# A change to a kernel

A Trainium2 kernel in raw Bass. Each change is traced through the code before it is run; then its result is given, and at the end why.

## The inputs

From the reference program:

~~~python
D_MODEL = 1024
BATCH = 1
SEQ = 512
DEPTH = 1
HEAD_DIM = 64
SB_HEADS = 8
SB_WIDTH = SB_HEADS * HEAD_DIM
RW_HEADS = 8
RW_WIDTH = RW_HEADS * HEAD_DIM
DECAY_LORA = 64
ICLR_LORA = 64
GATE_LORA = 160
N_BRANCHES = 2
SHIFT_WIDTH = 3 * RW_WIDTH + DECAY_LORA + ICLR_LORA + GATE_LORA
IN_COLS = 3 * SB_WIDTH + SHIFT_WIDTH + N_BRANCHES * D_MODEL
N_GROUPS = 4
EXPERTS_PER_GROUP = 8
N_EXPERTS = N_GROUPS * EXPERTS_PER_GROUP
TOP_K_IN_GROUP = 2
D_EXPERT = 512
Q_BLOCK = 128
NORM_EPS = 1e-6
GN_EPS = 64e-5
L2_EPS = 1e-12
kernel_name = 'hybrid_stickbreak_rwkv7_hmoe_block'
_drawn_inputs = setup_inputs
def setup_inputs(seed: int = 0) -> dict:
    key = jax.random.key(seed)
    ks = jax.random.split(key, 32)
    f32 = jnp.float32
    L = DEPTH
    def nrm(k, shape, scale):
        return jax.random.normal(k, shape, f32) * scale
    return {
        'x': nrm(ks[0], (BATCH, SEQ, D_MODEL), 1.0),
        'c': nrm(ks[1], (BATCH, D_MODEL), 1.0),
        'w_mod': nrm(ks[2], (L, D_MODEL, 6 * D_MODEL), 0.5 * D_MODEL ** -0.5),
        'b_mod': nrm(ks[3], (L, 6 * D_MODEL), 0.01),
        'norm_gains': 1.0 + nrm(ks[4], (L, 4, D_MODEL), 0.02),
        'w_in': nrm(ks[5], (L, D_MODEL, IN_COLS), D_MODEL ** -0.5),
        'gate_bias': nrm(ks[6], (L, N_BRANCHES * D_MODEL), 0.01),
        'shift_mu': jax.random.uniform(ks[7], (L, SHIFT_WIDTH), f32),
        'w0': nrm(ks[8], (L, RW_WIDTH), 0.5),
        'w_decay_up': nrm(ks[9], (L, DECAY_LORA, RW_WIDTH), 0.5 * DECAY_LORA ** -0.5),
        'a0': nrm(ks[10], (L, RW_WIDTH), 0.1),
        'w_iclr_up': nrm(ks[11], (L, ICLR_LORA, RW_WIDTH), ICLR_LORA ** -0.5),
        'w_gate_up': nrm(ks[12], (L, GATE_LORA, RW_WIDTH), GATE_LORA ** -0.5),
        'k_k': 0.85 + nrm(ks[13], (L, RW_WIDTH), 0.05),
        'k_a': 1.0 + nrm(ks[14], (L, RW_WIDTH), 0.05),
        'r_k': nrm(ks[15], (L, RW_HEADS, HEAD_DIM), 0.1),
        'lnx_w': 1.0 + nrm(ks[16], (L, RW_WIDTH), 0.02),
        'lnx_b': nrm(ks[17], (L, RW_WIDTH), 0.01),
        'w_o_sb': nrm(ks[18], (L, SB_WIDTH, D_MODEL), SB_WIDTH ** -0.5),
        'w_o_rw': nrm(ks[19], (L, RW_WIDTH, D_MODEL), RW_WIDTH ** -0.5),
        'w_out': nrm(ks[20], (L, D_MODEL, D_MODEL), D_MODEL ** -0.5),
        'w_group': nrm(ks[21], (L, D_MODEL, N_GROUPS), D_MODEL ** -0.5),
        'w_router': nrm(ks[22], (L, D_MODEL, N_EXPERTS), D_MODEL ** -0.5),
        'w_up1': nrm(ks[23], (L, N_EXPERTS, D_MODEL, D_EXPERT), D_MODEL ** -0.5),
        'w_up3': nrm(ks[24], (L, N_EXPERTS, D_MODEL, D_EXPERT), D_MODEL ** -0.5),
        'w_down': nrm(ks[25], (L, N_EXPERTS, D_EXPERT, D_MODEL), D_EXPERT ** -0.5),
    }
def setup_inputs(seed=0):
    import zlib
    import numpy as np
    out = dict(_drawn_inputs(seed))
    spreads = {}
    factors = {'gate_bias': 7.372, 'k_k': 4.407, 'lnx_w': 3.122, 'lnx_b': 8.0}
    for name, (base, spread) in spreads.items():
        noise = np.random.default_rng([zlib.crc32(name.encode()), seed]).standard_normal(out[name].shape)
        drawn = base * np.exp(spread * noise) if base else spread * noise
        out[name] = __import__('jax').numpy.asarray(drawn.astype(out[name].dtype))
    for name, factor in factors.items():
        out[name] = (out[name] * factor).astype(out[name].dtype)
    return out
~~~

## The kernel

This version passes the check below. Parts that the changes do not touch are left out, as marked.

~~~python
from contextlib import ExitStack
import numpy as np
import concourse.bass as bass
from concourse import mybir
F32 = mybir.dt.float32
F32R = mybir.dt.float32r
I32 = mybir.dt.int32
ALU = mybir.AluOpType
ACT = mybir.ActivationFunctionType
AX = mybir.AxisListType.X
P = 128
T = 512
D = 1024
KD = D // P
NT = T // P
# ... lines 16 to 20 left out
NCH = T // C
# ... lines 22 to 25 left out
NSET = 3
LOOPED = 30
MAXO = 18
LAST = LOOPED + MAXO
MAXB = LAST + E - LOOPED
# ... lines 31 to 39 left out
WID = [T - P * j for j in range(NT)]
ZW = 1280
_widths = [("ident", 128), ("ones", 128), ("eps", 4), ("ntri", 128), ("nones", 128), ("blk", 128), ("before", 128),
# ... lines 43 to 54 left out
_pw = _rows + [("c", 8), ("bmod", 16), ("g0", 8), ("silc", 8), ("omka", 4), ("A1", 8), ("SH1", 8), ("ss", 16), ("rs", 16),
# ... lines 56 to 62 left out
def constants():
# ... lines 64 to 69 left out
    put("ident", p == q)
# ... lines 71 to 74 left out
    put("before", p < q)
# ... lines 76 to 87 left out
    put("dest", np.concatenate([p + P * np.arange(4)[None, :] + T * ch - NOWHERE for ch in range(2)], 1))
    put("slot", p % CAP + CAP * np.array([[0, 1, 2, LAST, LAST + 1]]))
    put("eps", np.broadcast_to(np.array([[1e-6, 64e-5, 1.0, 0.0]]), (P, 4)))
    return m
def build(nc, x, c, w_mod, b_mod, gains, w_in, gate_bias, shift_mu, w0, w_decay_up, a0, w_iclr_up, w_gate_up,
# ... lines 93 to 95 left out
    with ctx:
# ... lines 97 to 100 left out
        h2_dram = nc.dram_tensor("h2_rows", [T, D], F32, kind="Internal").ap()
# ... lines 102 to 105 left out
        with (nc.sbuf_tensor("results", [P, D], F32R) as yo, nc.sbuf_tensor("key_rows", [P, 2, T], F32) as key_rows,
              nc.sbuf_tensor("key_diagonals", [P, 2, NT, P], F32) as key_diag):
            pass
        h_lo_first = sb("h_lower_first", [P, 6, T], F32R)
        with (nc.sbuf_tensor("w_upper", [P, 3, KD, P], F32R) as w_hi, nc.sbuf_tensor("h_lower_last", [P, 2, T], F32R) as h_lo_last,
              nc.sbuf_tensor("w_lower1", [P, 4096], F32R) as w_lo1, nc.sbuf_tensor("w_lower2", [P, 4096], F32R) as w_lo2,
              nc.sbuf_tensor("between0", [P, 6 * 2048], F32), nc.sbuf_tensor("wo1_lower", [P, KD, T], F32R) as wo1_lower,
              nc.sbuf_tensor("between1", [P, 7 * 2048], F32), nc.sbuf_tensor("h_upper", [P, KD, T], F32R) as h_hi):
            pass
        with nc.sbuf_tensor("m_lower", [P, KD, T], F32R) as m_lower:
            pass
        with (nc.sbuf_tensor("over0", [P, 4096], F32), nc.sbuf_tensor("wo0_lower", [P, KD, 512], F32R) as wo0_lower,
              nc.sbuf_tensor("over1", [P, 4096 + 1024], F32), nc.sbuf_tensor("m_upper0", [P, 6, 512], F32R) as m_upper0,
              nc.sbuf_tensor("over2", [P, 7 * 2048], F32), nc.sbuf_tensor("wo0_upper0", [P, 4, 512], F32R) as wo0_upper0,
              nc.sbuf_tensor("over3", [P, 2048], F32), nc.sbuf_tensor("wo0_upper1", [P, 4, 512], F32R) as wo0_upper1,
              nc.sbuf_tensor("over4", [P, 2048], F32), nc.sbuf_tensor("m_upper1", [P, 2, 512], F32R) as m_upper1,
              nc.sbuf_tensor("over5", [P, 3072], F32), nc.sbuf_tensor("wo1_upper", [P, KD, 512], F32R) as wo1_upper):
            pass
        with (nc.sbuf_tensor("on0", [P, 3 * 4096 + 2 * 2048], F32), nc.sbuf_tensor("orw_upper0", [P, 2, D], F32R) as orw_upper0,
              nc.sbuf_tensor("on1", [P, 5 * 2048], F32), nc.sbuf_tensor("orw_upper1", [P, 2, D], F32R) as orw_upper1,
              nc.sbuf_tensor("on2", [P, 2048], F32), nc.sbuf_tensor("y_lower", [P, FT, T], F32R) as y_lo,
              nc.sbuf_tensor("on3", [P, 3 * 2048], F32), nc.sbuf_tensor("orw_lower1", [P, 2, D], F32R) as orw_lower1):
            pass
        ring = sb("ring", [P, 3, 4096])
        with nc.sbuf_tensor("below", [P, 10 * 2048], F32), nc.sbuf_tensor("sp_parts", [P, 4, ZW], F32R) as sp_parts:
            pass
        with nc.sbuf_tensor("under_back", [P, 12 * 2048 + 512], F32), nc.sbuf_tensor("back", [P, NSET, T], F32R) as back:
            pass
        arena = sb("arena", [P, 17, 2048])
        hT = arena[:, 15:17, :].rearrange("p a (k t) -> p (a k) t", t=T)
        tri_r = sb("tri_r", [P, 2, P], F32R)
        prow = sb("prow", [NROW, P])
        raw = sb("raw", [P, 2, T + 1])
# ... lines 139 to 148 left out
        ps = ctx.enter_context(nc.psum_tensor("ps", [P, 8, 512], F32))
# ... lines 150 to 153 left out
        def V(name, i=None, n=1):
            a, w = PAR[name]
            return par[:, a:a + w] if i is None else par[:, a + i:a + i + n]
        def S(i, n=1):
# ... lines 158 to 196 left out
        h_first = S(3, 2).rearrange("p (k t) -> p k t", t=T)
# ... lines 198 to 203 left out
        osb = raw[:, :, 1:T + 1]
# ... lines 205 to 212 left out
        acc = x1
        x1_rows = [S(i)[:, 0:D] for i in (0, 1, 15, 16)]
        route2 = ST[:, :, :].rearrange("p b n -> p (b n)")
        key, w_slot, w_now, std2 = route2[:, 0:2 * NT], route2[:, 8:8 + MAXB], route2[:, 64:64 + NSET], route2[:, 72:72 + NT]
        slot_key = route2[:, 80:80 + NSET]
        selw = SAs[:, :, :].rearrange("p b n -> p (b n)")[:, 0:2 * NT * MAXB].rearrange("p (c t b) -> p c t b", c=2, t=NT)
        def two_banks(a):
            return a.rearrange("p (h n) -> p h n", h=2)
        def whole(t):
            return ps[:, FIN_BANK[t]:FIN_BANK[t] + 2, :]
# ... lines 223 to 240 left out
        act_link, dve_link = sem("act_link"), sem("dve_link")
# ... lines 242 to 274 left out
        register_pass = sem("register_pass")
        y_done, rstd1, x1_ready, rstd2, x1T_done, x1T_evac = (sem(n) for n in (
            "y_done", "rstd1", "x1_ready", "rstd2", "x1T_done", "x1T_evac"))
        half_squared = sem("half_squared")
        h2_moved, table_ready = sem("h2_moved"), sem("table_ready")
        logit_done, gsum_ready, oh_ready, rank_done, factor_ready, table_done, route_ready = (sem(n) for n in (
            "logit_done", "gsum_ready", "oh_ready", "rank_done", "factor_ready", "table_done", "route_ready"))
        w_in_sem = [[sem(f"expert_w{m}_in{u}") for m in range(3)] for u in range(NSET)]
        up_half = sem("up_half")
        zeroed, idx_link = sem("zeroed"), sem("idx_link")
        w_now_ready, back_step = sem("w_now_ready"), sem("back_step")
        back_done, back_added, yo_upper, x1_back = (sem(n) for n in (
            "back_done", "back_added", "yo_upper", "x1_back"))
        hg_done, hg_ready, up_done, sil_ready, hid_ready, ht_done, ht_ready, down_done, yo_ready = (sem(n) for n in (
            "hg_done", "hg_ready", "up_done", "sil_ready", "hid_ready", "ht_done", "ht_ready", "down_done", "yo_ready"))
# ... lines 290 to 295 stand in the diff
        N_SMALL = 1
        FILL_ATT = 2
        X_BANK = (0, 1, 2, 3, 4, 3, 5, 6)
        LATE_BANK = (2, 3, 4, 5, 2, 3, 2, 3)
        GRAM_FILL = (1, 2)
        GR_PART = 6
        GN_BANK = (0, 1, 6, 7, 4, 5, 0, 1)
        HP_BANK = (0, 1, 6, 7)
        wv = w_in.rearrange("o (k p) n -> p (o k) n", k=KD)
        mv = w_mod.rearrange("o (p k) n -> p (o k) n", k=KD)
        def win(a, n):
            return wv[:, :, a:a + n], KD * n
        mod = [(mv[:, :, 512 * j:512 * j + 512], 4096) for j in range(12)]
        wo = w_out.rearrange("o (k p) n -> p (o k) n", p=P)
        gate_q = [win(COL_GATE + 256 * j, 256) for j in range(8)]
# ... lines 311 to 323 left out
        before = {}
        for n, sl in enumerate(slot_of):
            shared = {1: (1, 3, 4), 3: (1, 3), 4: (1, 4)}.get(sl, (sl,))
            before[n] = max([i for i in range(n) if slot_of[i] in shared], default=None)
# ... lines 328 to 393 left out
        def _(sp):
            sp.wait_ge(params_in, 16 * N_SMALL)
            for n, (name, src, width, sl) in enumerate(chunk_table):
                if before[n] is not None:
                    s, v = used_by(before[n])
# ... lines 399 to 439 left out
            sp.wait_ge(h2_moved, 16 * NT)
# ... lines 441 to 464 left out
            with sp.Else():
                sp.nop()
            sp.nop()
            again = sp.value_load(nblk_i[0:1, 20:21], min_val=LOOPED // NSET - 1, max_val=(LOOPED + MAXO) // NSET - 1)
            for u in range(E - LOOPED):
                sp.wait_ge(up_half, NSET * again + (u + 1))
                sp.sem_inc(register_pass, 1)
                load_expert(sp, u, 0, LOOPED + u)
                sp.wait_ge(up_done, NSET * again + (u + 1))
                sp.sem_inc(register_pass, 1)
                load_expert(sp, u, 1, LOOPED + u)
                sp.wait_ge(down_done, NSET * again + (u + 1))
                sp.sem_inc(register_pass, 1)
                load_expert(sp, u, 2, LOOPED + u)
            sp.wait_ge(up_done, NSET * again + NSET)
# ... lines 480 to 489 stand in the diff
                pool.wait_ge(h_rounded, k + 1)
                nc.gpsimd.tensor_tensor(h_lo[k], h_first[:, k, :], h_hi[:, k, :].bitcast(F32), ALU.subtract).then_inc(h_split[0], 1)
            pool.wait_ge(pa_done, N_RW + 6 * FT)
            for k in range(KD):
                nc.gpsimd.tensor_tensor(hT[:, k, :], h_hi[:, k, :].bitcast(F32), h_lo[k].bitcast(F32), ALU.add).then_inc(h_split[0], 1)
            def diag(buf, ready):
                for j in range(NT):
                    v = buf[:, OFF[j]:OFF[j] + P]
                    last = nc.gpsimd.affine_select(out=v, in_=v, compare_op=ALU.is_gt, fill=0.0, base=0,
                                                   pattern=[[1, P]], channel_multiplier=-1)
                last.then_inc(ready, 1)
            for p in range(NH // 2):
                for i in range(2):
                    pool.wait_ge(sp_ready, 2 * p + i + 1)
                    diag(e_buf[i], sp_masked)
# ... lines 505 to 530 left out
            pool.wait_ge(h2_moved, 16 * NT)
            pool.wait_ge(table_ready, 1)
            def gather_rows(u, index):
                nc.gpsimd.indirect_dma_start(
                    out=hrow[u], out_offset=None, in_=h2_dram, in_offset=bass.IndirectOffsetOnAxis(ap=index, axis=0),
                    bounds_check=T - 1, oob_is_err=False).then_inc(hrow_in[u], 16)
# ... lines 537 to 539 left out
            again = pool.value_load(nblk_i[0:1, 20:21], min_val=LOOPED // NSET - 1, max_val=(LOOPED + MAXO) // NSET - 1)
            pool.wait_ge(x1T_done, NT + 1)
            nc.gpsimd.memset(S(3), 0.0)
            nc.gpsimd.memset(S(4), 0.0).then_inc(zeroed, 1)
            pool.wait_ge(table_ready, 2)
            nc.gpsimd.tensor_copy(w_now, w_slot[:, 0:NSET]).then_inc(w_now_ready, NSET)
            with pool.Fori(0, again) as it:
                for u in range(NSET):
                    pool.wait_ge(hg_done, NSET * it + (u + 1))
                    nc.gpsimd.tensor_copy(idx_now[:, u:u + 1], idx_i[:, bass.ds(NSET * it + (NSET + u), 1)]).then_inc(idx_link, 1)
                    pool.wait_ge(idx_link, NSET * it + (u + 1))
                    pool.sem_inc(register_pass, 1)
                    gather_rows(u, idx_now[:, u:u + 1])
                    pool.wait_ge(yo_ready, NSET * it + (u + 1))
                    nc.gpsimd.tensor_copy(w_now[:, u:u + 1], w_slot[:, bass.ds(NSET * it + (NSET + u), 1)]).then_inc(w_now_ready, 1)
            for u in range(E - LOOPED):
# ... lines 556 to 563 stand in the diff
        def _(act):
            links = [0]
            def link(ins):
                links[0] += 1
                ins.then_inc(act_link, 1)
                act.wait_ge(act_link, links[0])
            A = nc.scalar.activation
            act.dma_start(V("c"), c.rearrange("o (p k) -> p (o k)", k=KD)).then_inc(params_in, 16)
            act.dma_start(cst[:, 0:NEARLY], consts[:, 0:NEARLY]).then_inc(consts_in, 16)
            act.dma_start(xin[:, :, :], x.rearrange("o (t p) n -> p (o t) n", p=P)).then_inc(x_in, 16)
            act.wait_ge(params_in, 16 * N_SMALL)
            link(A(V("silc"), V("c"), ACT.Sigmoid))
            act.dma_start(erow[0:2 * KD, :], b_mod[0:1, 0:2 * D].rearrange("o (f p) -> (o f) p", p=P)).then_inc(rows_in, 16)
            act.dma_start(erow[2 * KD:3 * KD, :], gains[0, 0:1, :].rearrange("g (f p) -> (g f) p", p=P)).then_inc(rows_in, 16)
            act.wait_ge(prow_zero, 1)
# ... lines 579 to 591 left out
            nc.scalar.preload_act_table_set("natural_log_exp_and_others")
# ... lines 593 to 595 left out
            link(A(V("ss", 0, 4), V("ss", 0, 4), ACT.Ln, scale=1.0 / D, bias=eps_rms))
            A(V("rs", 8, 4), V("ss", 0, 4), ACT.Exp, scale=-0.5).then_inc(rstd0, 1)
            act.wait_ge(mod_done, 1)
            def weight_upper(n):
# ... lines 600 to 603 left out
                A(upper(n), chunk(name, KD)[:, ks, cols], ACT.Copy).then_inc(w_rounded, 1)
            weight_upper(0)
            weight_upper(1)
            for k in range(KD):
# ... lines 608 to 610 left out
                if k % 2 == 0:
                    act.wait_ge(xT_done, k + 1)
                    A(h_first[:, k, :], ps[:, X_BANK[k], :], ACT.Identity, scale=V("A1", k), bias=V("SH1", k)).then_inc(xT_even, 1)
# ... lines 614 to 616 left out
                A(h_hi[:, k, :], h_first[:, k, :], ACT.Copy).then_inc(h_rounded, 1)
            g = 0
            def evac(dst, func, **kw):
                nonlocal g
                act.wait_ge(pa_done, g + 1)
                bank = ps[:, g % 6, 0:T]
# ... lines 623 to 626 left out
            for n in range(N_RW):
                if n >= 2:
                    act.wait_ge(shifted, n - 1)
                evac(raw[0:32 if n == 2 else P, n % 2, 1:T + 1], ACT.Copy)
# ... lines 631 to 640 left out
            for f in range(FT):
                evac(S4(s_g)[:, f, :], ACT.Copy)
            act.wait_ge(cum_ready, 1)
            A(S(s_P), S(s_cum), ACT.Exp, scale=-DECAY)
            A(S(s_Pi), S(s_cum), ACT.Exp, scale=DECAY)
            A(S(s_sig), S(s_sig), ACT.Exp, scale=-DECAY).then_inc(exps_ready, 1)
# ... lines 647 to 649 left out
            A(S(s_kk2), S(s_kk2), ACT.Exp, scale=-0.5).then_inc(rn_ready, 1)
            for f in range(FT):
                weight_upper(N_RW + 4 + f)
                evac(S4(s_q)[:, f, :], ACT.Copy, scale=HD ** -0.5)
            for f in range(FT):
                weight_upper(N_RW + 8 + f)
                evac(S4(s_ka)[:, f, :], ACT.Copy)
            act.wait_ge(tok_src, 1)
            for t in range(NT):
                evac(S4(s_va)[:, t, :], ACT.Copy)
            for n in range(0, 3 * NCH, 2):
# ... lines 661 to 663 left out
                A(dst[0:64, cc, :, :], src[:, :, 0:64], ACT.Copy)
                A(dst[64:128, cc, :, :], src[:, :, 64:128], ACT.Copy).then_inc(tr_act, 1)
            act.wait_ge(lora_in, 16 * 5)
            A(tri_r[:, 0, :], K("ntri"), ACT.Copy)
            A(tri_r[:, 1, :], K("nones"), ACT.Copy).then_inc(lora_tri, 1)
            nc.scalar.preload_act_table_set("natural_log_exp_and_others")
            def log_term(h):
# ... lines 671 to 675 left out
                link(A(l_buf[i], l_buf[i], ACT.Exp, scale=-1.0))
                A(l_buf[i], l_buf[i], ACT.Ln, bias=one).then_inc(log_ready, 1)
            def round_term(h):
                act.wait_ge(sp_masked, h + 1)
                A(sp_hi[h % 2], e_buf[h % 2], ACT.Copy).then_inc(sp_rounded, 1)
# ... lines 681 to 686 left out
            def values_out(p):
                act.wait_ge(av_all, 2 * p + 2)
                A(S4(s_q)[:, p, :], ps[:, 6, :], ACT.Copy).then_inc(ysb_ready, 1)
# ... lines 690 to 702 left out
            for place in (s_X, s_W):
                A(S(place).rearrange("p (g t) -> p g t", t=C), eyeb, ACT.Copy).then_inc(eye_copied, 1)
# ... lines 705 to 708 left out
            def w_out_of_psum(n):
# ... lines 710 to 714 left out
                A(by_parity(chk[s_W][:, n % FT]), ps[:, 0:2, 0:256].rearrange("p h (c t) -> p h c t", t=C),
                  ACT.Copy).then_inc(invw_evac, 1)
            def swap_halves(f):
                act.wait_ge(gram_evac, 3 * f + 1)
                turned = lambda i, a: by_parity(chk[i][a:a + HD, f])[:, 1 - f % 2]
                A(turned(s_XT, HD), turned(s_W, 0), ACT.Copy)
                A(turned(s_XT, 0), turned(s_W, HD), ACT.Copy).then_inc(invt_swap, 1)
            def output_evac(n):
# ... lines 723 to 725 left out
                A(osb[:, n % 2, :], ps[:, 2 + n % 2, :], ACT.Copy).then_inc(osb_evac, 1)
# ... lines 727 to 738 left out
            for b in range(4):
                act.wait_ge(hp_done, 2 * (b // 2) + 2)
                for f0 in range(2):
                    first = 4 * (b // 2) + (b + f0) % 2
                    A(tok[s_H][:, first:first + 3:2, f0::2, :],
                      ps[:, HP_BANK[b], :].rearrange("p (c f d) -> p c f d", c=2, f=FT)[:, :, f0::2, :],
                      ACT.Copy).then_inc(hp_evac, 1)
            act.wait_ge(modc_turned, 1)
            A(shift_row, ps[:, 3, P:P + NG + E], ACT.Copy)
            link(A(prow[0:32, :], ps[0:32, 3, 0:P], ACT.Copy))
# ... lines 749 to 752 left out
            for cc in range(NCH):
# ... lines 754 to 756 left out
                A(SAs[:, cc % 2, :].rearrange("p (g b v) -> p g b v", b=2, v=HD),
                  ps[:, 4:6, 256:384].rearrange("p b (g v) -> p g b v", v=HD), ACT.Copy).then_inc(sa_evac, 1)
                act.wait_ge(yc_done, cc + 1)
                for a in (0, HD):
                    A(S4(s_y)[a:a + HD, :, C * cc:C * cc + C],
                      ps[HD - a:2 * HD - a, 7 if cc % 2 else 0, 0:256].rearrange("p (f t) -> p f t", f=FT),
                      ACT.Copy).then_inc(yc_evac, 1)
# ... lines 764 to 767 left out
            nc.scalar.preload_act_table_set("natural_log_exp_and_others")
# ... lines 769 to 771 left out
            for f in range(FT):
                act.wait_ge(gn_sqsum, f + 1)
                link(A(S4(s_y2)[:, f, :], ps[:, GN_BANK[4 + f], :], ACT.Ln, scale=1.0 / HD, bias=eps_gn))
                A(S4(s_y2)[:, f, :], S4(s_y2)[:, f, :], ACT.Exp, scale=-0.5).then_inc(gn_rstd, 1)
            for f in range(FT):
                act.wait_ge(yrw_ready, f + 1)
                A(y_hi[f], S4(s_y)[:, f, :], ACT.Copy).then_inc(h_rounded, 1)
            gate_evac(6)
            gate_evac(7)
            nc.scalar.preload_act_table_set("natural_log_exp_and_others")
            def output_weight_upper(half, k):
                A(wo_hi[half][k], chunk(("WO1", "WO0")[half], KD)[:, k, :], ACT.Copy).then_inc(w_rounded, 1)
            arrived(act, "WO1")
            for k in range(KD):
                output_weight_upper(0, k)
                act.wait_ge(merged_ready, k + 1)
                A(m_hi[k], merged[:, k, :], ACT.Copy).then_inc(h_rounded, 1)
# ... lines 789 to 793 left out
            for t in range(NT):
                act.wait_ge(y_done, t + 1)
                link(A(squares[:, 0:512], ps[:, t, :], ACT.Square, accum_out=V("ss", t)))
                A(V("ss", t), V("ss", t), ACT.Identity, scale=1.0 / D, bias=eps_rms).then_inc(half_squared, 1)
            for t in range(NT):
# ... lines 799 to 801 left out
                link(A(V("ss", 4 + t), V("ss", 4 + t), ACT.Ln, scale=1.0 / D, bias=V("ss", t)))
                A(V("rs", 4 + t), V("ss", 4 + t), ACT.Exp, scale=-0.5).then_inc(rstd1, 1)
                act.wait_ge(x1_ready, 2 * t + 2)
                if t == NT - 1:
                    act.wait_ge(x1T_done, NT + 1)
                    A(hT[:, 0:4, P * t:P * t + P], ps[:, 2, :].rearrange("p (k t) -> p k t", k=4), ACT.Copy).then_inc(x1T_evac, 1)
                link(A(squares, x1[:, t, :], ACT.Square, accum_out=V("ss", 8 + t)))
                link(A(V("ss", 8 + t), V("ss", 8 + t), ACT.Ln, scale=1.0 / D, bias=eps_rms))
                A(V("rs", 8 + t), V("ss", 8 + t), ACT.Exp, scale=-0.5).then_inc(rstd2, 1)
                if t < NT - 1:
                    act.wait_ge(x1T_done, t + 1)
                    A(hT[:, :, P * t:P * t + P], psf[:, 1024 * (t % 2):1024 * (t % 2) + D].rearrange("p (k t) -> p k t", k=KD),
                      ACT.Copy).then_inc(x1T_evac, 1)
                act.wait_ge(rstd2, t + 1)
                if t >= 2:
                    act.wait_ge(h2_moved, 16 * t)
                link(A(h2tok[:, t % 2, :], x1[:, t, :], ACT.Copy, scale=V("rs", 8 + t)))
                act.dma_start(h2_dram[P * t:P * t + P, :], h2tok[:, t % 2, :]).then_inc(h2_moved, 16)
            act.wait_ge(oh_ready, 2)
            A(rt[:, 16:32], rt[:, 0:16], ACT.Exp)
            A(rt[:, 36:40], rt[:, 32:36], ACT.Exp).then_inc(gsum_ready, 1)
# ... lines 823 to 859 stand in the diff
            def link(ins):
                links[0] += 1
                ins.then_inc(dve_link, 1)
                dve.wait_ge(dve_link, links[0])
            TT, TS, STT, CP = (nc.vector.tensor_tensor, nc.vector.tensor_scalar, nc.vector.scalar_tensor_tensor,
                               nc.vector.tensor_copy)
            nc.vector.memset(prow[:, :], 0.0).then_inc(prow_zero, 1)
            link(nc.vector.memset(silp[:, :, :], 0.0))
            nc.vector.memset(raw[:, :, 0:1], 0.0)
            dve.wait_ge(act_link, 1)
            TT(silp[:, :, 0:1], V("silc").rearrange("p (k o) -> p k o", o=1), V("c").rearrange("p (k o) -> p k o", o=1),
               ALU.mult).then_inc(silp_ready, 1)
            link(TT(V("silc"), V("silc"), V("c"), ALU.mult))
            def mod_rows_out(j):
                dve.wait_ge(mod_done, j + 1)
                row, half = EARLY[j] // 2, EARLY[j] % 2
                CP(acc_e[:, row, 512 * half:512 * half + 512], ps[:, 5 + j % 2, :]).then_inc(acc_ready, 1)
            def late_steps(j, ks):
                acc, src = acc_l[j], chunk(f"MOD{4 + j}", KD)
                if ks[0] == 0:
                    arrived(dve, f"MOD{4 + j}")
                for k in ks:
                    if k == 0:
                        ins = TS(acc, src[:, k, :], V("silc", 0), None, ALU.mult)
                    else:
                        ins = STT(acc, src[:, k, :], V("silc", k), acc, ALU.mult, ALU.add)
# ... lines 886 to 896 left out
            for t in range(NT):
                TS(xn[:, t, :], xin[:, t, :], V("rs", 8 + t), None, ALU.mult).then_inc(xn_ready, 1)
# ... lines 899 to 904 left out
            def modulation_columns(half):
# ... lines 906 to 909 left out
                STT(V("A1", at, 4), V("A1", at, 4), 1.0, V("g0", at, 4), ALU.add, ALU.mult).then_inc(modcol_ready, 1)
# ... lines 911 to 932 left out
            for n, (m, dst, r_) in enumerate(order):
# ... lines 934 to 937 left out
                link(TT(dst, b[:, 0:T], b[:, 1:T + 1], ALU.subtract))
                STT(dst, dst, V("mu", m)[0:r_, :], b[:, 1:T + 1], ALU.mult, ALU.add).then_inc(shifted, 1)
# ... lines 940 to 968 left out
            link(STT(ARv[:, :, 0, :], P3(s_kk), -1.0, P3(s_sig), ALU.mult, ALU.mult))
# ... lines 970 to 976 left out
            for f in range(FT):
                ins = STT(S4(s_a)[:, f, :], S4(s_r)[:, f, :], V("rk", f), S4(s_k)[:, f, :], ALU.mult, ALU.mult)
# ... lines 979 to 1000 left out
            for p in range(NH // 2):
                if p >= 1:
                    dve.wait_ge(av_all, 2 * p)
                for i in range(2):
                    dve.wait_ge(log_ready, 2 * p + i + 1)
                    STT(e_buf[i], z_of[i], 0.0, l_buf[i], ALU.max, ALU.add).then_inc(sp_ready, 1)
# ... lines 1007 to 1013 left out
            for j in range(NH):
                dve.wait_ge(lcol_done, j + 1)
                TT(own[:, j % 4], ps[:, LATE_BANK[j], :].rearrange("p (q n) -> p q n", q=4),
                   K("ident").rearrange("p (o n) -> p o n", o=1).broadcast_to((P, 4, P)), ALU.mult).then_inc(lcol_evac, 1)
# ... lines 1018 to 1025 left out
            def late_columns():
                link(TT(modc, modc, V("bl", 0, 32), ALU.add))
                for m, (plus, gi) in enumerate(((0.0, 0), (0.0, None), (1.0, 1), (0.0, 2))):
                    if gi is not None:
                        ins = STT(V("modc", 8 * m, 8), V("modc", 8 * m, 8), plus, V("gl", 8 * gi, 8), ALU.add, ALU.mult)
# ... lines 1031 to 1087 left out
            for f in range(FT):
                dve.wait_ge(gn_sum, f + 1)
                STT(S4(s_y)[:, f, :], ps[:, GN_BANK[f], :], -1.0 / HD, S4(s_y)[:, f, :], ALU.mult, ALU.add).then_inc(yrw_mean, 1)
            for f in range(FT):
# ... lines 1092 to 1094 left out
                link(STT(y, y, V("lnw", f), S4(s_bonus)[:, f, :], ALU.mult, ALU.add))
                STT(y, y, V("lnb", f), S4(s_g)[:, f, :], ALU.add, ALU.mult).then_inc(yrw_ready, 1)
# ... lines 1097 to 1119 left out
            ident3 = K("ident").rearrange("p (o q) -> p o q", o=1)
# ... lines 1121 to 1126 left out
            def logits_out(t):
                dve.wait_ge(logit_done, t + 1)
                return STT(logits[:, t, :], ps[:, 4 + t, 0:NG + E], V("rs", 8 + t), shift_row, ALU.mult, ALU.add)
            def choose(t0):
                t1 = t0 + 2
                of = lambda a: a[:, t0:t1]
                def first_max(vals, n, mx, oh_, tmp, idx):
                    link(TT(of(tmp), of(vals), bc(of(mx), n), ALU.is_lt))
                    link(STT(of(tmp), of(tmp), 64.0, io[:, :, 0:n].broadcast_to((P, 2, n)), ALU.mult, ALU.add))
# ... lines 1136 to 1147 left out
                link(STT(of(ml), of(oh1), -2 * BIG, of(ml), ALU.mult, ALU.add))
# ... lines 1149 to 1152 left out
            for t in range(NT):
# ... lines 1154 to 1162 left out
                STT(x1[:, t, 512:1024], y_late[:, t, :], V("rs", 4 + t), x1[:, t, 512:1024], ALU.mult, ALU.add).then_inc(x1_ready, 1)
                STT(x1[:, t, 0:512], y, V("rs", 4 + t), x1[:, t, 0:512], ALU.mult, ALU.add).then_inc(x1_ready, 1)
# ... lines 1165 to 1173 left out
            STT(turn.rearrange("p (c t) -> p c t", c=2), i_g.rearrange("p t o -> p o t").broadcast_to((P, 2, NT)), -float(EG),
# ... lines 1175 to 1199 left out
            link(STT(blk_, bs_, -1.0, q_, ALU.add, ALU.add))
            link(TT(blk_, blk_, place, ALU.subtract))
            link(STT(blk_, q_, 0.0, blk_, ALU.is_gt, ALU.mult))
            TT(blk_, blk_, place, ALU.add)
            link(STT(rk_, turn, 2.0, rk_, ALU.mult, ALU.add))
            link(STT(rr, q_, -float(CAP), rk_, ALU.mult, ALU.add))
# ... lines 1206 to 1214 left out
            link(TS(second, where, float(T), -float(T), ALU.is_ge, ALU.mult))
            TT(idx_i[:, :], where[0:CAP], second[0:CAP], ALU.add).then_inc(table_ready, 1)
            link(STT(key, blk_, float(CAP), rr, ALU.mult, ALU.add))
# ... lines 1218 to 1232 left out
            TS(nblk_i[0:1, 20:21], rt[0:1, 288:289], float(LOOPED // NSET - 1), None, ALU.add).then_inc(route_ready, 1)
            dve.wait_ge(gsum_ready, 1)
            gs = o1(rt[:, 64:68])
            link(nc.vector.tensor_reduce(gs, rt[:, 16:32].rearrange("p (t n) -> p t n", t=NT), AX, ALU.add))
            link(STT(rt[:, 68:72], rt[:, 36:40], 1.0, rt[:, 64:68], ALU.add, ALU.mult))
            link(nc.vector.reciprocal(routf[:, 0:4], rt[:, 68:72]))
            link(TT(routf[:, 4:8], routf[:, 0:4], rt[:, 36:40], ALU.mult))
            CP(slot_key, K("slot")[:, 0:NSET]).then_inc(back_step, 1)
            dve.wait_ge(route_ready, 1)
            again = dve.value_load(nblk_i[0:1, 20:21], min_val=LOOPED // NSET - 1, max_val=(LOOPED + MAXO) // NSET - 1)
            def rows_turned_in(count):
                dve.wait_ge(hg_done, count)
                for k in range(KD):
                    last = TS(hgT[:, k, :], ps[:, 0, CAP * k:CAP * k + CAP], V("A1", k), V("SH1", k), ALU.mult, ALU.add)
                last.then_inc(hg_ready, 1)
# ... lines 1248 to 1257 stand in the diff
            turn_steps = 2 * NSET + 1
            def back_rows(u, turn):
                b, slot = back[:, u, :], slot_key[:, u:u + 1]
                if u == 0:
                    dve.wait_ge(back_step, turn_steps * turn + 1)
                TS(b, key_rows[:, 0, :], slot, None, ALU.is_equal).then_inc(back_step, 1)
                dve.wait_ge(back_step, turn_steps * turn + (2 * u + 2))
                STT(b, key_rows[:, 1, :], slot, b.bitcast(F32), ALU.is_equal, ALU.add).then_inc(back_step, 1)
                if u == NSET - 1:
                    dve.wait_ge(back_step, turn_steps * turn + turn_steps)
                    TS(slot_key, slot_key, float(NSET * CAP), None, ALU.add).then_inc(back_step, 1)
            def expert_dve(before, rows, weight, first=False, last=False):
                if not first:
                    add_back(0, NT * before - 3)
                    add_back(1, NT * before - 2)
                rows()
                dve.wait_ge(sil_ready, before + 1)
                TT(hid, sil, ps[:, UP_BANK, 256:512], ALU.mult).then_inc(hid_ready, 1)
                dve.wait_ge(ht_done, before + 1)
                CP(hidT, ps[:, 1, 0:256]).then_inc(ht_ready, 1)
                if first:
                    dve.wait_ge(table_done, 3)
                    CP(w_slot, ps[:, BACK_BANK[0], 0:MAXB]).then_inc(table_ready, 1)
                    dve.wait_ge(table_ready, 2)
                if not last:
                    rows_turned_in(before + 2)
# ... lines 1284 to 1290 stand in the diff
            for i in range(N2):
                TS(ohw[:, i, :], K("iota64")[:, 0:MAXB], blk_[:, i:i + 1], routf[:, i:i + 1], ALU.is_equal, ALU.mult).then_inc(factor_ready, 1)
            dve.wait_ge(table_done, 2)
            CP(key_rows[:, :, :], ps[:, BACK_BANK[1]:BACK_BANK[1] + 2, :]).then_inc(back_added, 1)
            dve.wait_ge(back_added, 1)
            dve.wait_ge(zeroed, 2)
            for u in range(NSET):
                expert_dve(u, lambda: back_rows(u, 0), w_now[:, u:u + 1], first=(u == 0))
            with dve.Fori(0, again) as it:
                for u in range(NSET):
                    expert_dve(NSET * it + (NSET + u), lambda: back_rows(u, it + 1), w_now[:, u:u + 1])
            def back_rows_last(u):
                b, slot = back[:, u, :], K("slot")[:, NSET + u:NSET + u + 1]
                link(TS(b, key_rows[:, 0, :], slot, None, ALU.is_equal))
                STT(b, key_rows[:, 1, :], slot, b.bitcast(F32), ALU.is_equal, ALU.add)
            for u in range(E - LOOPED):
                expert_dve(NSET * again + (NSET + u), lambda: back_rows_last(u), w_slot[:, LAST + u:LAST + u + 1],
                           last=(u == E - LOOPED - 1))
            row2 = row_out.rearrange("p (h n) -> p h n", h=2)
# ... lines 1310 to 1328 stand in the diff
            ident = K("ident")
            pe.wait_ge(consts_in, 16)
            def mod_rows(i):
                w = chunk(f"MOD{EARLY[i]}", KD)
                arrived(pe, f"MOD{EARLY[i]}")
                if i >= 2:
                    pe.wait_ge(acc_ready, i - 1)
                for k in range(KD):
                    q = 32 * (k % 4)
                    last = mm(ps[q:q + 32, 5 + i % 2, :], silp[:, k, :], w[:, k, :], start=(k < 4), stop=(k >= 4))
                last.then_inc(mod_done, 1)
            def mod_columns(i):
                pe.wait_ge(acc_ready, i + 1)
                row, half = EARLY[i] // 2, EARLY[i] % 2
                for k in range(4 * half, 4 * half + 4):
# ... lines 1344 to 1346 left out
            def x_transpose_tile(k):
                for t in range(NT):
                    last = tr(ps[:, X_BANK[k], P * t:P * t + P], xn[:, t, P * k:P * k + P], ident)
# ... lines 1350 to 1353 left out
            tr(ps[:, 7, P:P + NROW], prow[:, :], ident[0:NROW, 0:NROW])
            tr(ps[:, 7, 2 * P:2 * P + 3 * KD], erow, ident[0:3 * KD, 0:3 * KD]).then_inc(rows_turned, 1)
# ... lines 1356 to 1449 left out
            for n in range(3 * NCH):
# ... lines 1451 to 1455 left out
                for f in range(FT):
                    last = tr(ps[0:64, n % 6, P * f:P * f + P], S4(src)[:, f, C * cc:C * cc + C], ident)
# ... lines 1458 to 1460 left out
            def scores(p):
                if p >= 1:
                    pe.wait_ge(att_ready, 2 * p)
                for j in (0, 1, 3, 2):
                    for a in (0, HD):
                        o = (1536 if a else 0) + OFF[j]
                        last = mm(psf[:, o:o + WID[j]], S4(s_ka)[a:a + HD, p, P * j:P * j + P],
                                  S4(s_q)[a:a + HD, p, P * j:T], start=(j != 3), stop=True, skip_group_check=True)
# ... lines 1469 to 1478 left out
            def values(p):
                pe.wait_ge(gs_evac, 2 * p + 2)
                pe.wait_ge(att_masked, 2 * p + 2)
                for j in range(NT):
                    for a in (0, HD):
                        h = 2 * p + a // HD
                        last = mm(ps[a:a + HD, 6, P * j:T], S4(s_va)[:, j, HD * h:HD * h + HD],
# ... lines 1486 to 1613 left out
            tr(ps[0:32, 3, 0:P], V("modc", 0, 32), ident)
# ... lines 1615 to 1701 left out
            def transposes_x1(t):
                if t:
                    pe.wait_ge(x1T_evac, t)
                for half in (1, 0):
                    pe.wait_ge(x1_ready, 2 * t + 2 - half)
                    for k in range(4 * half, 4 * half + 4):
                        last = tr(psf[:, 1024 * (t % 2) + P * k:1024 * (t % 2) + P * k + P], x1[:, t, P * k:P * k + P], ident)
# ... lines 1709 to 1746 left out
            def ranks(t0):
                pe.wait_ge(oh_ready, t0 // 2 + 1)
                mm(ps[:, 4, E * t0:E * (t0 + 2)], K("before"), oh[:, t0:t0 + 2, :], start=(t0 == 0), stop=False, skip_group_check=True)
# ... lines 1750 to 1765 left out
            def turn_rows(u, count):
                pe.wait_ge(hrow_in[u], count * 16)
                pe.sem_inc(register_pass, 1)
                hv = hrow[u].rearrange("p (q k) -> p k q", k=KD)
                for k in range(KD):
                    last = tr(ps[:, 0, CAP * k:CAP * k + CAP], hv[:, k, :], ident[0:CAP, 0:CAP])
                last.then_inc(hg_done, 1)
            def send_back(u, t, bank):
                for h in range(2):
                    ins = mm(ps[:, bank + h, :], back[:, u, P * t:P * t + P], yo[:, 512 * h:512 * h + 512], start=True, stop=True)
                return ins
            def expert_up(u, it, before):
                pe.wait_ge(hg_ready, NSET * it + (u + 1))
                pe.wait_ge(w_in_sem[u][0], it * 32 + 32)
                for k in range(KD):
                    if k == KD // 2:
                        last.then_inc(up_half, 1)
                        if before is not None:
                            pe.wait_ge(yo_ready, before)
                            pe.wait_ge(back_added, NT * before - 3)
                            for t in range(2):
                                send_back((u - 1) % NSET, t, BACK_BANK[t]).then_inc(back_done, 1)
# ... lines 1788 to 1792 left out
            def expert_down(u, it, before):
                pe.wait_ge(hid_ready, NSET * it + (u + 1))
                for j in range(2):
                    last = tr(ps[:, 1, P * j:P * j + P], hid.rearrange("p (n j) -> p j n", j=2)[:, j, :], ident)
                last.then_inc(ht_done, 1)
                if before is not None:
                    pe.wait_ge(back_added, NT * before - 1)
                    for t in (2, 3):
                        send_back((u - 1) % NSET, t, BACK_BANK[t]).then_inc(back_done, 1)
# ... lines 1802 to 1823 left out
                last.then_inc(table_done, 1)
            turn_rows(0, 1)
            def expert(u, turn, before, last=False):
                expert_up(u, turn, before)
                if before is None:
                    slot_weights()
                if not last:
                    turn_rows((u + 1) % NSET, turn + (1 if u + 1 < NSET else 2))
                expert_down(u, turn, before)
            for u in range(NSET):
                expert(u, 0, u if u else None)
            pe.wait_ge(route_ready, 1)
            again = pe.value_load(nblk_i[0:1, 20:21], min_val=LOOPED // NSET - 1, max_val=(LOOPED + MAXO) // NSET - 1)
            with pe.Fori(0, again) as it:
                for u in range(NSET):
# ... lines 1839 to 1849 stand in the diff
def kernel(**inputs):
    import concourse.bacc as bacc
    from concourse.bass_utils import run_bass_kernel_spmd
    nc = bacc.Bacc("TRN2", target_bir_lowering=False, num_devices=1, dynamic_dma_scratch_size=4096)
    arrays, args = {}, []
    for name in _INS:
        a = np.ascontiguousarray(inputs[name])
        arrays[f"in_{name}"] = a
        args.append(nc.dram_tensor(f"in_{name}", a.shape, mybir.dt.from_np(a.dtype), kind="ExternalInput").ap())
    arrays["in_consts"] = constants()
    args.append(nc.dram_tensor("in_consts", (P, NCONST), F32, kind="ExternalInput").ap())
    args.append(nc.dram_tensor("out_0", (1, T, D), F32, kind="ExternalOutput").ap())
    build(nc, *args)
    r = run_bass_kernel_spmd(nc, [arrays], core_ids=[0])
    return r.results[0]["out_0"]
~~~

## The check

Each version is built for the chip and then run in the instruction-level simulator with its race detector on. The run must end, and the outputs must be finite and agree with the reference within bounds. A version can fail by a data race, a semaphore race, a deadlock, NaN or inf, wrong values, a read of memory that it has not written, or a refusal by the build. The simulator fills memory that was never written with NaN and refuses most reads of bytes that still belong to an earlier tile. The race detector takes semaphore waits and drains, with what follows from them, as order. Queue order serves between TensorE's matmuls and transposes, except in the row-tile case below; on another engine it does not order a compute instruction's write after an earlier compute instruction's read, whatever the distance. It also counts as data races, when nothing orders them, two engines on one PSUM bank and 32-partition quadrant, reads included; two matmuls from different row tiles of one tiling mode into one bank and quadrant; and two Pool instructions in which different Q7 cores both read or both write the same 16 partitions, the cores being counted from each operand's start partition. A wait on an engine's compute instruction covers its earlier compute instructions. Most reads of SBUF or PSUM bytes last written under another tensor's name are refused, padding included.

## Change 1, to the kernel above

~~~diff
--- before.py
+++ after.py
@@ -290,6 +290,7 @@
         hrow_in = [sem(f"hrow_in{u}") for u in range(NSET)]
         UP_BANK, DOWN_BANK = 2, 3
         BACK_BANK, FIN_BANK = (4, 6, 4, 6), (4, 6, 0, 2)
+        SUMMED_BY_PE = (0, 3)
         fin_ss, fin_sum, fin_row, fin_rstd, first_ready, fin_ready = (sem(n) for n in (
             "fin_ss", "fin_sum", "fin_row", "fin_rstd", "first_ready", "fin_ready"))
         out_stored = sem("out_stored")
@@ -480,10 +481,13 @@
             sp.sem_inc(register_pass, 1)
             for t in range(NT):
                 sp.dma_start(x1_rows[t], h2_dram[P * t:P * t + P, :]).then_inc(h2_moved, 16)
-            for t in range(NT):
-                sp.wait_ge(*((first_ready, t + 1) if t < NT - 1 else (fin_ready, 1)))
+            for t in range(NT - 1):
+                sp.wait_ge(*((first_ready, t + 1) if t < 2 else (fin_ready, 1)))
                 sp.dma_start(out[0, P * t:P * t + P, :], acc[:, t, :]).then_inc(out_stored, 16)
-            sp.wait_ge(out_stored, 16 * NT)
+            for h in range(2):
+                sp.wait_ge(fin_ready, h + 2)
+                sp.dma_start(out[0, P * (NT - 1):T, 512 * h:512 * h + 512], acc[:, NT - 1, 512 * h:512 * h + 512]).then_inc(out_stored, 16)
+            sp.wait_ge(out_stored, 16 * (NT + 1))
         @block.gpsimd
         def _(pool):
             for k in range(0, KD, 2):
@@ -556,8 +560,11 @@
                 pool.wait_ge(hg_done, NSET * again + (u + 1))
                 pool.sem_inc(register_pass, 1)
                 gather_rows(u, idx_i[:, LAST + u:LAST + u + 1])
-            for t in range(NT - 1):
-                pool.wait_ge(fin_row, t + 1)
+            pool.wait_ge(h2_moved, 2 * 16 * NT)
+            for t in range(NT):
+                nc.gpsimd.tensor_scalar(x1_rows[t], x1_rows[t], std2[:, t:t + 1], None, ALU.mult).then_inc(x1_back, 1)
+            for t in range(2):
+                pool.wait_ge(fin_row, 2 * t + 1)
                 pool.wait_ge(x1_back, t + 1)
                 nc.gpsimd.tensor_tensor(acc[:, t, :], acc[:, t, :], x1_rows[t], ALU.add).then_inc(first_ready, 1)
         @block.scalar
@@ -823,37 +830,32 @@
             act.wait_ge(route_ready, 1)
             nc.scalar.preload_act_table_set("silu_and_others")
             again = act.value_load(nblk_i[0:1, 20:21], min_val=LOOPED // NSET - 1, max_val=(LOOPED + MAXO) // NSET - 1)
-            def expert_act(blocks, weight, loaded=None):
+            def expert_act(blocks, weight, loaded=None, final=False):
                 act.wait_ge(up_done, blocks)
                 A(sil, ps[:, UP_BANK, 0:256], ACT.Silu).then_inc(sil_ready, 1)
+                if final:
+                    nc.scalar.preload_act_table_set("natural_log_exp_and_others")
                 if loaded is not None:
                     act.wait_ge(w_now_ready, loaded)
                 act.wait_ge(down_done, blocks)
                 for a, h in ((0, 0), (HD, 512)):
                     last = A(yo[a:a + HD, h:h + 512], ps[a:a + HD, DOWN_BANK, :], ACT.Copy, scale=weight[a:a + HD, :])
-                last.then_inc(yo_upper, 1)
+                    if final or a:
+                        last.then_inc(yo_upper, 1)
             for u in range(NSET):
                 expert_act(u + 1, w_now[:, u:u + 1], NSET)
             with act.Fori(0, again) as it:
                 for u in range(NSET):
                     expert_act(NSET * it + (NSET + u + 1), w_now[:, u:u + 1], NSET * it + (NSET + u + 1))
             expert_act(NSET * again + (NSET + 1), w_slot[:, LAST:LAST + 1])
-            expert_act(NSET * again + (NSET + 2), w_slot[:, LAST + 1:LAST + 2])
-            act.wait_ge(h2_moved, 2 * 16 * NT)
-            def x1_scaled(t):
-                A(x1_rows[t], x1_rows[t], ACT.Copy, scale=std2[:, t:t + 1]).then_inc(x1_back, 1)
-            x1_scaled(0)
-            x1_scaled(1)
-            nc.scalar.preload_act_table_set("natural_log_exp_and_others")
-            def square_sum(t):
-                act.wait_ge(fin_ss, t + 1)
+            expert_act(NSET * again + (NSET + 2), w_slot[:, LAST + 1:LAST + 2], final=True)
+            for t in range(NT):
+                act.wait_ge(*((fin_sum, t + 1) if t in SUMMED_BY_PE else (fin_ss, t)))
+                if t == NT - 1:
+                    act.wait_ge(fin_row, 2)
                 link(A(two_banks(fin_sq), whole(t), ACT.Square, accum_out=V("ss", 12 + t)))
                 link(A(V("ss", 12 + t), V("ss", 12 + t), ACT.Ln, scale=1.0 / D, bias=eps_rms))
                 A(V("rs", 12 + t), V("ss", 12 + t), ACT.Exp, scale=-0.5).then_inc(fin_rstd, 1)
-            for t in range(NT):
-                square_sum(t)
-                if t == 0:
-                    x1_scaled(2)
         @block.vector
         def _(dve):
             links = [0]
@@ -1248,10 +1250,13 @@
             def add_back(t, sent):
                 dve.wait_ge(back_done, sent)
                 TT(two_banks(acc[:, t, :]), two_banks(acc[:, t, :]), ps[:, BACK_BANK[t]:BACK_BANK[t] + 2, :], ALU.add).then_inc(back_added, 1)
-            def yo_lower(blocks, weight):
+            def yo_lower(blocks, weight, final=False):
                 dve.wait_ge(yo_upper, blocks)
                 for a, h in ((0, 0), (HD, 512)):
                     o = HD - a
+                    if final and a:
+                        last.then_inc(yo_ready, 1)
+                        dve.wait_ge(yo_upper, blocks + 1)
                     last = STT(yo[o:o + HD, h:h + 512], ps[a:a + HD, DOWN_BANK, :], weight[a:a + HD, :],
                                yo[a:a + HD, h:h + 512].bitcast(F32), ALU.mult, ALU.subtract)
                 last.then_inc(yo_ready, 1)
@@ -1284,7 +1289,7 @@
                 if not first:
                     add_back(2, NT * before - 1)
                     add_back(3, NT * before)
-                yo_lower(before + 1, weight)
+                yo_lower(before + 1, weight, last)
             rows_turned_in(1)
             nc.vector.reciprocal(std2, V("rs", 8, NT))
             ohw = selw.rearrange("p c t b -> p (c t) b")
@@ -1310,19 +1315,25 @@
             def last_added(t):
                 dve.wait_ge(fin_sum, t + 1)
                 TT(whole(t), two_banks(acc[:, t, :]), whole(t), ALU.add).then_inc(fin_ss, 1)
-            def scaled_row(t):
+            def scaled_row(t, to):
                 dve.wait_ge(fin_rstd, t + 1)
-                return STT(two_banks(acc[:, t, :]), whole(t), V("rs", 12 + t), row2, ALU.mult, ALU.mult)
-            last_added(0)
+                return STT(to, whole(t), V("rs", 12 + t), row2, ALU.mult, ALU.mult)
             last_added(1)
-            scaled_row(0).then_inc(fin_row, 1)
+            scaled_row(0, two_banks(acc[:, 0, :])).then_inc(fin_row, 1)
             last_added(2)
-            scaled_row(1).then_inc(fin_row, 1)
-            last_added(3)
-            scaled_row(2).then_inc(fin_row, 1)
-            link(scaled_row(3))
-            dve.wait_ge(h2_moved, 2 * 16 * NT)
-            STT(acc[:, 3, :], x1_rows[3], std2[:, 3:4], acc[:, 3, :], ALU.mult, ALU.add).then_inc(fin_ready, 1)
+            dve.wait_ge(fin_sum, NT)
+            dve.wait_ge(fin_row, 1)
+            TT(whole(0), whole(3), row2, ALU.mult).then_inc(fin_row, 1)
+            scaled_row(1, two_banks(acc[:, 1, :])).then_inc(fin_row, 1)
+            link(scaled_row(2, whole(2)))
+            dve.wait_ge(x1_back, 3)
+            TT(two_banks(acc[:, 2, :]), whole(2), two_banks(x1_rows[2]), ALU.add).then_inc(fin_ready, 1)
+            dve.wait_ge(fin_rstd, NT)
+            dve.wait_ge(x1_back, NT)
+            dve.wait_ge(fin_row, 2)
+            for h in range(2):
+                STT(acc[:, 3, 512 * h:512 * h + 512], ps[:, FIN_BANK[0] + h, :], V("rs", 12 + 3), x1_rows[3][:, 512 * h:512 * h + 512],
+                    ALU.mult, ALU.add).then_inc(fin_ready, 1)
         @block.tensor
         def _(pe):
             mm, tr = nc.tensor.matmul, nc.tensor.transpose
@@ -1839,11 +1850,26 @@
                     expert(u, it + 1, NSET * it + (NSET + u))
             expert(0, again + 1, NSET * again + NSET)
             expert(1, again + 1, NSET * again + (NSET + 1), last=True)
-            pe.wait_ge(yo_ready, NSET * again + (NSET + 2))
+            def carried_sums(t):
+                for h in range(2):
+                    mm(ps[:, FIN_BANK[t] + h, :], ident, acc[:, t, 512 * h:512 * h + 512], start=True, stop=False)
+            def last_block(t, h):
+                return mm(ps[:, FIN_BANK[t] + h, :], back[:, 1, P * t:P * t + P], yo[:, 512 * h:512 * h + 512],
+                          start=t not in SUMMED_BY_PE, stop=True)
             pe.wait_ge(back_added, NT * NSET * again + (NT * (NSET + 1) + 1))
             pe.sem_inc(register_pass, 1)
-            for t in range(NT):
-                send_back(1, t, FIN_BANK[t]).then_inc(fin_sum, 1)
+            carried_sums(0)
+            pe.wait_ge(yo_ready, NSET * again + (NSET + 2))
+            pe.sem_inc(register_pass, 1)
+            for t in range(3):
+                last_block(t, 0)
+            pe.wait_ge(yo_ready, NSET * again + (NSET + 3))
+            pe.sem_inc(register_pass, 1)
+            for t in range(3):
+                last_block(t, 1).then_inc(fin_sum, 1)
+            carried_sums(3)
+            last_block(3, 0)
+            last_block(3, 1).then_inc(fin_sum, 1)
 _INS = ['x', 'c', 'w_mod', 'b_mod', 'norm_gains', 'w_in', 'gate_bias', 'shift_mu', 'w0', 'w_decay_up', 'a0',
         'w_iclr_up', 'w_gate_up', 'k_k', 'k_a', 'r_k', 'lnx_w', 'lnx_b', 'w_o_sb', 'w_o_rw', 'w_out',
         'w_group', 'w_router', 'w_up1', 'w_up3', 'w_down']
~~~

### Trace

1. The hunks in order.
- Adds `SUMMED_BY_PE = (0, 3)`.
- SP: tiles 0 and 1 are stored on `first_ready`, tile 2 on `fin_ready` 1, tile 3 in halves on `fin_ready` 2 and 3; `out_stored` target 80.
- Pool: scales all four `x1_rows` by `std2` (`x1_back`), then adds tiles 0 and 1 on `fin_row` 1 and 3.
- ACT: the final expert increments `yo_upper` per half; `x1_scaled` is removed; the Square loop waits on `fin_sum` or `fin_ss`, plus `fin_row` 2 for t=3.
- DVE `yo_lower`: the final call increments `yo_ready` twice.
- DVE tail: rewritten over `whole(t)`, `FIN_BANK = (4, 6, 0, 2)`.
- PE tail: `carried_sums` and `last_block` on `acc`, `yo`, `back`.

2. Counts. `x1_back`: four increments, waits up to 4. `fin_ss`: two increments, ACT waits 1 and 2. `fin_row`: three, waits 1, 2, 3. `fin_ready`: 1 + 2 = 3. `fin_sum`: 3 + 1 = 4. `out_stored`: 3 + 2 DMAs give 80 = `16 * (NT + 1)`. With N = 3·again (27 for again = 9), `yo_upper` ends at N+6; DVE waits N+5, then `blocks + 1` = N+6. `yo_ready` ends at N+6; PE waits N+5, then N+6. Each of these semaphores has one incrementing engine.

3. Split `yo`. ACT a=0 reads bank 3 partitions 0:64 and writes `yo[0:64, 0:512]`. ACT a=64 reads partitions 64:128 and writes `yo[64:128, 512:1024]`. DVE a=0, after N+5, reads bank 3 partitions 0:64 and writes `yo[64:128, 0:512]`. Do ACT a=64 and DVE a=0 collide on bank 3? The Trainium skill, PSUM — Partial Sum Buffer, states that different quadrants of one bank may be accessed together; these are quadrants 2-3 against 0-1. `last_block(t, 0)` reads columns 0:512, complete at `yo_ready` N+5, and writes banks 4, 6, 0, none of them bank 3.

4. `carried_sums(0)` writes banks 4-5 and reads `acc[:, 0]` after `back_added >= 12·again + 17`. One increment comes from the `key_rows` copy; experts before=1..N+4 give four each, total 4N+17 = 12·again+17. The wait therefore covers every `add_back`, including reads of banks 4-7 and the writes of `acc[:, 3]`. Operands `ident` and `acc` carry no F32R cast in the printed code; their declarations are left out.

5. Accumulation flags. Bank 4: `carried_sums` start=True, `last_block(0, 0)` start=False; bank 5 likewise. Tiles 1 and 2 start fresh in banks 6, 7, 0, 1. `carried_sums(3)` starts banks 2 and 3. No other matmul starts in those banks between the two halves of a group. Bank 3 is overwritten after `yo_ready` N+6, which covers both DVE reads and, through `yo_upper` N+6, both ACT reads. Bank 2's readers, Silu and `TT(hid, ...)`, precede those increments on their engines. Bank 1's `CP(hidT, ...)` precedes `yo_lower`, and bank 0's last `rows_turned_in` belongs to the previous expert.

6. ACT t=0 waits `fin_sum` 1 and squares banks 4-5. PE writes banks 7, 1, 2, 3 afterwards. `scaled_row(0)` reads banks 4-5 after `fin_rstd` 1, which follows the Square, so the two readers are ordered.

7. `last_added(1)` updates banks 6-7 after `fin_sum` 2; ACT t=1 waits `fin_ss` 1; `scaled_row(1)` waits `fin_rstd` 2. Its write of `acc[:, 1]` after the read in `last_added(1)` is ordered by the chain `fin_ss` 1, Square, `fin_rstd` 2. Tile 2: `last_added(2)`, `fin_ss` 2, Square, `fin_rstd` 3, then in-place `scaled_row(2, whole(2))` with `link`. The following TT into `acc[:, 2]` sits behind the link and `x1_back` 3.

8. `TT(whole(0), whole(3), row2, ALU.mult)` writes banks 4-5 and reads banks 2-3. `dve.wait_ge(fin_row, 1)` orders the write after `scaled_row(0)`'s read, and so after ACT's Square t=0. `fin_sum` 4 covers PE's writes to banks 2-3. It has one PSUM input, provided `row_out` is SBUF, as its use beside `whole(t)` in `scaled_row` requires. Would ACT's Square t=3 read banks 2-3 together with it? `act.wait_ge(fin_row, 2)` closes that, since this TT is the second increment.

9. Final STTs: `ps[:, 4 + h] * rs[15] + x1_rows[3]`, after `fin_rstd` 4, `x1_back` 4, `fin_row` 2. The value is sum·row·rstd + x1 row·std2, as before. The write of `acc[:, 3]` after PE's read in `carried_sums(3)` is covered by `fin_sum` 4. `acc[:, 0]` is rewritten after `fin_rstd` 1, behind `fin_sum` 1, which covers `carried_sums(0)`.

10. Deadlock? ACT t=3 needs `fin_row` 2; DVE reaches that TT with `fin_sum` 4 and `fin_rstd` 1 only. Pool's tile 1 needs `fin_row` 3, after `fin_rstd` 2. `x1_back` does not depend on the tail, as all four scalings precede the `fin_row` waits. SP's order first_ready 1, 2, fin_ready 1, 2, 3 can be met. No cycle forms.

11. Pool scaling. `h2_moved >= 128` is the full count of eight DMAs. Is the read of `std2` ordered after DVE's `reciprocal(std2, ...)`? The reciprocal follows `rows_turned_in(1)` and precedes the first `expert_dve`, whose `CP(w_slot, ...)` raises `table_ready` to 2. Pool waits `table_ready` 2 earlier, which covers it.

12. Pool neighbours. Four consecutive `tensor_scalar` instructions with no wait between them read `std2[:, 0:1]` to `std2[:, 3:4]`, different bytes, all from partition 0 over 128 partitions, so each core meets only its own 16 partitions. The outputs are disjoint slots 0, 1, 15, 16. The add of tile t waits `x1_back` t+1. The instruction before them is a gather DMA of `h2_dram`, which is only read. The definition of `hrow` is left out; the reload into `x1_rows` itself is unchanged.

13. Removed waits. ACT's `h2_moved` wait went with `x1_scaled`; ACT no longer touches `x1_rows`. DVE's `h2_moved` wait is replaced by `x1_back`, which follows Pool's wait. Is `fin_sq` written over something the reload touches, or that `h2_moved` guarded? Its definition is left out. Successive writes of `fin_sq` are separated by `link`. Formerly Square t waited `fin_ss`, a DVE event; t=0 now waits `fin_sum` 1, behind `yo_ready` N+6, which still covers all earlier DVE work.

14. The table preload now follows the last Silu on ACT's queue. The Copy instructions after it exist in every set, as the Trainium skill, ScalarE: Activation LUTs, states for the cheap functions. It touches no tensor. The Pool `tensor_scalar` has SBUF operands only, with an fp32 pointer scalar.

15. Weighing. No printed line yields a race, a miscount or a cycle. The riskiest new access is DVE's read of banks 2-3 beside ACT's Square of tile 3, closed by `act.wait_ge(fin_row, 2)`; next is the reuse of banks 4-5, closed by `dve.wait_ge(fin_row, 1)`. The remaining doubt lies in the unseen placement of `fin_sq` and the dtypes in `carried_sums`. The version is expected to pass.

Verdict before the run: it passes the check (chance of passing: 77 in 100).

### Result

The version passed the check. It also gave the right result on a Trainium2 chip.

## Why change 1 passed

A near version failed with a data race:

~~~text
PsumBankConflict: PSUM bank conflict (core 0): Activation READ(ps) and the earlier DVE READ(ps) both use PSUM bank 2, partitions 0-31, and nothing orders them: the earlier instruction is DVE instruction #1136 and engine Activation is only synchronized with DVE instructions through #1134.
Prior Instruction I-2905 : DVE TensorTensor wait:S[fin_row]>=1 out=[dt.float32@ps_set+2048:[[4096, 128], [1, 1024]]] in=[dt.float32@ps_set+1024:[[4096, 128], [1, 1024]], dt.float32@raw_set:[[1026, 128], [1, 1024]]] op=AluOpType.mult  update:S[fin_row]++1
[cut]
~~~

From that version to this one:

~~~diff
--- before.py
+++ after.py
@@ -565,5 +565,5 @@
                 nc.gpsimd.tensor_scalar(x1_rows[t], x1_rows[t], std2[:, t:t + 1], None, ALU.mult).then_inc(x1_back, 1)
             for t in range(2):
-                pool.wait_ge(fin_row, t + 1)
+                pool.wait_ge(fin_row, 2 * t + 1)
                 pool.wait_ge(x1_back, t + 1)
                 nc.gpsimd.tensor_tensor(acc[:, t, :], acc[:, t, :], x1_rows[t], ALU.add).then_inc(first_ready, 1)
@@ -852,4 +852,6 @@
             for t in range(NT):
                 act.wait_ge(*((fin_sum, t + 1) if t in SUMMED_BY_PE else (fin_ss, t)))
+                if t == NT - 1:
+                    act.wait_ge(fin_row, 2)
                 link(A(two_banks(fin_sq), whole(t), ACT.Square, accum_out=V("ss", 12 + t)))
                 link(A(V("ss", 12 + t), V("ss", 12 + t), ACT.Ln, scale=1.0 / D, bias=eps_rms))
@@ -1320,8 +1322,8 @@
             scaled_row(0, two_banks(acc[:, 0, :])).then_inc(fin_row, 1)
             last_added(2)
-            scaled_row(1, two_banks(acc[:, 1, :])).then_inc(fin_row, 1)
             dve.wait_ge(fin_sum, NT)
             dve.wait_ge(fin_row, 1)
             TT(whole(0), whole(3), row2, ALU.mult).then_inc(fin_row, 1)
+            scaled_row(1, two_banks(acc[:, 1, :])).then_inc(fin_row, 1)
             link(scaled_row(2, whole(2)))
             dve.wait_ge(x1_back, 3)
@@ -1329,5 +1331,5 @@
             dve.wait_ge(fin_rstd, NT)
             dve.wait_ge(x1_back, NT)
-            dve.wait_ge(fin_row, 3)
+            dve.wait_ge(fin_row, 2)
             for h in range(2):
                 STT(acc[:, 3, 512 * h:512 * h + 512], ps[:, FIN_BANK[0] + h, :], V("rs", 12 + 3), x1_rows[3][:, 512 * h:512 * h + 512],
~~~

The rule comes from the Trainium skill, PSUM — Partial Sum Buffer: two engines on one bank and quadrant collide, reads against reads included. The message applies the same rule.

The exposed place is tile 3. `FIN_BANK[3]` is 2, so `whole(3)` is banks 2-3. `fin_sum` 4 releases two readers, DVE's `TT(whole(0), whole(3), row2, ALU.mult)` and ACT's Square. That TT is the second `fin_row` increment, and `act.wait_ge(fin_row, 2)` holds the Square behind it.

The near version lacks this wait. Its I-2905 is that TT: input `ps_set+1024` is bank 2, output `ps_set+2048` is bank 4. The Activation read is unnamed, but the Square of `whole(3)` is the only Activation instruction left to read bank 2 once `fin_sum` has reached 4. ACT was synchronized with DVE only through #1134, likely `last_added(2)` by way of `fin_ss` 2. `scaled_row(1)` followed, then the TT as #1136. This version also moves the TT ahead of `scaled_row(1)`, so count 2 names it.

The TT is new. In the original kernel every Square waited on `fin_ss` and every `scaled_row` on `fin_rstd`, so the two engines alternated on each bank.

This version also gave the right result on a chip. The near version on a chip: not run.

The trace in hindsight. Step 8 decided it by tying `act.wait_ge(fin_row, 2)` to the TT as the second increment, and step 15 ranked that access first. The counts hold: `out_stored` 80, `back_added` 12·again + 17, `yo_ready` N+6.

Steps 4, 12 and 13 rested on left-out lines: the declaration of `acc`'s storage and of the constants behind `ident`, `hrow`, and `fin_sq`. The pass settles that the build accepts the operands of `carried_sums` and that the detector found no race on `fin_sq`. Step 8 inferred that `row_out` is SBUF; the message shows the operand as `raw_set`, an SBUF tensor.

To carry over. When one TensorE increment releases both a ScalarE and a VectorE reader of the same PSUM bank and quadrant, check for a wait between the two readers. Recount that its value names the instruction that reads the bank.
